# A change to a kernel

A Trainium2 kernel in raw Bass. Each change is traced through the code before it is run; then its result is given, and at the end why.

## The inputs

From the reference program:

~~~python
D_MODEL = 1024
BATCH = 1
SEQ = 256
DEPTH = 1
CHUNK = 64
Q_BLOCK = 128
TOKEN_BLOCK = 128
EPS = 1e-6
SB_HEADS = 8
SB_HEAD_DIM = 64
SB_WIDTH = SB_HEADS * SB_HEAD_DIM
MLA_HEADS = 8
MLA_NOPE_DIM = 64
MLA_ROPE_DIM = 32
MLA_QK_DIM = MLA_NOPE_DIM + MLA_ROPE_DIM
MLA_V_DIM = 64
MLA_Q_RANK = 384
MLA_KV_RANK = 256
MLA_WIDTH = MLA_HEADS * MLA_V_DIM
ROPE_THETA = 10000.0
MIX_WIDTH = SB_WIDTH + MLA_WIDTH
IN_SPLITS = (SB_WIDTH, 2 * SB_WIDTH, 3 * SB_WIDTH,
             3 * SB_WIDTH + MLA_Q_RANK,
             3 * SB_WIDTH + MLA_Q_RANK + MLA_KV_RANK)
IN_PROJ_WIDTH = 3 * SB_WIDTH + MLA_Q_RANK + MLA_KV_RANK + MLA_ROPE_DIM
PEER_HEADS = 8
PEER_N_KEYS = 128
PEER_N_EXPERTS = PEER_N_KEYS * PEER_N_KEYS
PEER_KEY_DIM = 256
PEER_HALF_DIM = PEER_KEY_DIM // 2
PEER_TOPK = 16
DEPTH_2 = 2
GRID_W = 64
CTX_LEN = 256
FOURIER_WIDTH = D_MODEL // 4
FOURIER_GROUPS = 4
FOURIER_GROUP_DIM = FOURIER_WIDTH // FOURIER_GROUPS
DIFF_WIDTH = D_MODEL - FOURIER_WIDTH
def setup_inputs(seed=0):
    out = dict(first_inputs(seed))
    for name, value in second_inputs(seed + 1).items():
        if name != "x":
            out[name + "_2"] = value
    return out
def setup_inputs(seed=0):
    import zlib
    import numpy as np
    out = dict(_drawn_inputs(seed))
    spreads = {}
    factors = {'cq_norm': 5.559,
     'ckv_norm': 3.715,
     'q_norm': 4.879,
     'k_norm': 4.94,
     'sb_out_norm': 4.996,
     'mla_out_norm': 5.003,
     'ffn_norm': 8.0,
     'peer_w_q': 4.932,
     'peer_sub_keys': 4.917,
     'peer_u': 5.431,
     'peer_v': 4.919,
     'mix_norm_g_2': 2.792,
     'ev_lambda_q2_2': 8.0,
     'ev_lambda_k2_2': 8.0,
     'ev_subln_g_2': 25.98,
     'od_pw1_b_2': 43.292,
     'od_dw_b_2': 34.499,
     'od_ln_g_2': 91.336,
     'od_ln_b_2': 200.0,
     'od_pw2_b_2': 156.907,
     'ada_b_2': 3.474,
     'ffn_norm_g_2': 8.0,
     'ev_lambda_q1_2': 6.025,
     'ev_lambda_k1_2': 3.77}
    for name, (base, spread) in spreads.items():
        noise = np.random.default_rng([zlib.crc32(name.encode()), seed]).standard_normal(out[name].shape)
        drawn = base * np.exp(spread * noise) if base else spread * noise
        out[name] = __import__('jax').numpy.asarray(drawn.astype(out[name].dtype))
    for name, factor in factors.items():
        out[name] = (out[name] * factor).astype(out[name].dtype)
    return out
~~~

## The kernel

This version passes the check below. Parts that the changes do not touch are left out, as marked.

~~~python
from contextlib import ExitStack
import numpy as np
import concourse.bass as bass
from concourse import mybir
ALU = mybir.AluOpType
ACT = mybir.ActivationFunctionType
F32 = mybir.dt.float32
F32R = mybir.dt.float32r
I32 = mybir.dt.int32
U32 = mybir.dt.uint32
AX = mybir.AxisListType
P = 128
T = 256
TB = T // P
D = 1024
KC = D // P
# ... lines 17 to 20 left out
ATT = 3 * P
NKEY, TOPK, PH = 128, 16, 8
J = 128
UT = J // 2
H2, VD = 6, 128
S2 = 2 * T
FF = 2816
# ... lines 28 to 34 stand in the diff
NB = 4
LAMBDA_INIT = 0.2
FF_PEEL, FF_UNROLL, FF_LOOPS = 3, 4, 4
GB = 4
# ... lines 39 to 44 left out
def plan_tiles():
# ... lines 46 to 55 left out
    for layer in range(2):
# ... lines 57 to 62 left out
        t.append(("d", layer, NF - 1))
# ... lines 64 to 68 left out
def diff_order():
    for i in range(2 * H2 + 3):
        if i < 2 * H2:
            yield "s2", i
        if 2 <= i < 2 * H2 + 2:
# ... lines 74 to 79 stand in the diff
    g += uq + [("in", 2)] + ukv + [("in", 3), ("in", 4), ("in", 5)]
    for i, new, one, two_, three, four in attention_rounds():
        if three is not None:
            g.append(("pT", three))
        if new is not None:
            g.append(("z", new))
        if one is not None:
            g.append(("t", one))
        if new is not None:
            g.append(("qkT", new))
# ... lines 90 to 107 left out
    for what, i in diff_order():
        if what == "s2":
            g += [("s2", i, 0), ("s2", i, 1)]
        else:
            g.append((what, i))
    g += [("sn", p) for p in range(3)] + [("eo", c) for c in range(4)]
# ... lines 114 to 121 stand in the diff
    return g
TILES = plan_tiles()
GROUPS = plan_groups()
TILE_NO = {name: n for n, name in enumerate(TILES)}
GROUP_NO = {name: n for n, name in enumerate(GROUPS)}
# ... lines 127 to 130 left out
BY_POOL = ("in", "pq", "u", "ek", "ev", "eq", "ef", "pw1", "a", "b")
# ... lines 132 to 142 left out
LAST_TILE |= {(k, c): TILE_NO[k, 2 * c + 1] for k, n in (("in", 9), ("pq", 8), ("pw1", 8)) for c in range(n)}
# ... lines 144 to 149 left out
        LAST_TILE["fb", _l, _f] = TILE_NO["b", _l, _f]
def bank_fills(name):
    n = GROUP_NO[name]
# ... lines 153 to 162 stand in the diff
    for name, n in table:
        out[name] = (at, at + n)
        at += n
    return out, at
def build(nc, d):
    with ExitStack() as ctx:
        def sb(name, shape, dt=F32):
            return ctx.enter_context(nc.sbuf_tensor(name, shape, dt))
        def sem(name):
            return ctx.enter_context(nc.semaphore(name))
# ... lines 173 to 189 left out
        ms = sb("ms", [P, T])
        rms = sb("rms", [P, T])
        rinv = sb("rinv", [P, T])
# ... lines 193 to 195 left out
        small = sb("small", [P, 64])
# ... lines 197 to 200 left out
        acc = [ctx.enter_context(nc.psum_tensor(f"acc{i}", [P, 512], F32)) for i in range(4)]
        def par(name):
            return prm[:, po[name][0]:po[name][1]]
        def con(name):
            return cst[:, co[name][0]:co[name][1]]
        ident, ones, iota = con("ident"), con("ones"), con("iota")
        ntri, nones, mask = con("ntri"), con("nones"), con("mask")
        def cut(spec, base=0):
            out, at = {}, base
            for name, n in spec:
                out[name] = arena[:, at:at + n]
                at += n
            assert at <= J * T, at
            return out
# ... lines 215 to 255 left out
        c2o, c2n = offsets(CONSTS2)
# ... lines 257 to 273 left out
        E01 = [a3[k].rearrange("p (b s) -> p b s", b=2) for k in ("E0", "E1")]
        aT = a3["aT"].rearrange("p (s t) -> p s t", s=4)
        oT = a3["oT"].rearrange("p (h t) -> p h t", h=H2)
# ... lines 277 to 289 stand in the diff
        low_by_pool, low_by_dve = sem("low_by_pool"), sem("low_by_dve")
        tile_used = sem("tile_used")
        h_made = sem("h_made")
# ... lines 293 to 303 left out
        act_step, dve_step = sem("act_step"), sem("dve_step")
        squares = sem("squares")
        root = sem("root")
        normed = sem("normed")
# ... lines 308 to 338 left out
        conv_sum = sem("conv_sum")
        centred = sem("centred")
        silued = sem("silued")
        final = sem("final")
        o_done, o_moved = sem("o_done"), sem("o_moved")
        mo_done, mo_moved = sem("mo_done"), sem("mo_moved")
        latent_weights = sem("latent_weights")
# ... lines 346 to 351 stand in the diff
            eng.wait_ge(tile_used, at(it, per, split_no, n + 1))
        def split_high(n, it=None, per=0):
            eng, q = nc.scalar, split_no(n)
# ... lines 355 to 358 left out
            nc.scalar.activation(wh[:, q % 2, :], ring[:, s, :], ACT.Copy).then_inc(high_ready, 1)
# ... lines 360 to 374 left out
        def full(eng, name):
            b = GROUP_NO[name] % NB
            if name in LAST_TILE:
                used(eng, LAST_TILE[name])
            else:
                eng.wait_ge(bank_full[b], bank_fills(name))
            return psr[b]
        def drains(ins, name):
            return ins.then_inc(bank_drained[GROUP_NO[name] % NB], 1)
        def drained(eng, name):
            b, u = use(GROUP_NO[name], NB)
            eng.wait_ge(bank_drained[b], u + 1)
# ... lines 387 to 409 left out
        def _(sp):
            src = {"in": d["w_in"], "wo": d["w_o"], "pq": d["w_q"],
# ... lines 412 to 414 left out
            def released(n, it=None, per=0):
                kind, c = TILES[n][0:2]
# ... lines 417 to 444 left out
            while n < len(TILES):
                kind = TILES[n][0]
# ... lines 447 to 469 left out
        def _(pe):
            mm = nc.tensor.matmul
            g_at = [0]
            def bank(name):
                assert GROUPS[g_at[0]] == name, (GROUPS[g_at[0]], name)
                b, u = use(g_at[0], NB)
                g_at[0] += 1
                if u:
                    pe.wait_ge(bank_drained[b], u)
                return psr[b]
            def fills(ins, name):
                ins.then_inc(bank_full[GROUP_NO[name] % NB], 1)
# ... lines 482 to 485 left out
            def norm(k, n, src=None):
                ps = bank(("norm", k))
                assert n == NORM_CHUNKS[k]
                for c in range(n):
                    if c % 2 == 0:
                        pe.wait_ge(squares, squares_before(k) + c // 2 + 1)
                    last = mm(ps[:, 0:T], ones, sq[:, c * T:(c + 1) * T], start=(c == 0), stop=(c == n - 1))
# ... lines 493 to 502 stand in the diff
            def split_product(n, products, starts=(), low_first=False, it=None, per=0, turn=None, weights_move=False):
                b = split_no(n) % 2
                def one(out, w, a, start=False, stop=False):
                    a, w = (w, a) if weights_move else (a, w)
                    return mm(out, w, a, start=start, stop=stop, skip_group_check=True)
                pe.wait_ge(high_ready, at(it, per, split_no, n) + 1)
                for q, (out, cols, hi, lo) in enumerate(products):
                    if turn is not None and q % 2 == 0 and q < KC:
                        pe.wait_ge(h_low, 4 * turn + q // 2 + 1)
# ... lines 512 to 524 left out
            def split_features(kind, c, groups, turn=None, chunks=(0, 1)):
                banks = [(bank(name), parts) for name, parts in groups]
                for m in chunks:
                    split_product(TILE_NO[kind, 2 * c + m],
                                  [(ps[:, m * T:(m + 1) * T], chunk(k), *parts(k)) for ps, parts in banks for k in range(KC)],
                                  range(0, KC * len(banks), KC) if m == 0 else (), turn=turn if m == 0 else None)
                return banks[0][0]
# ... lines 532 to 539 left out
            def h_parts(k):
# ... lines 541 to 558 left out
            def columns(pair):
                pe.wait_ge(rows_copied, pair + 1)
                for m in range(2):
                    n = 4 * pair + 2 * m
                    last = mm(acc[0][:, n:n + 2], rows[:, pair % 2, m * P:(m + 1) * P], con("sel"), start=True, stop=True,
                              skip_group_check=True)
# ... lines 565 to 596 left out
            pe.wait_ge(normed, 2)
            latent("uq", wuq, cqn, 3, 384)
            project_in(2)
            pe.wait_ge(normed, 3)
# ... lines 601 to 713 left out
            def expert_out(it=None, first=False):
                for j in range(KC):
# ... lines 716 to 719 left out
                    def products(act_part, weights, start=False, stop=False):
                        for tb in range(TB):
                            for half in range(2):
                                last = mm(acc[2 * tb + half][:, :], act_part[:, j, tb * P:(tb + 1) * P],
                                          weights[:, w, half * 512:(half + 1) * 512], start=start, stop=stop,
                                          skip_group_check=True)
# ... lines 726 to 811 left out
            def ffn(layer):
                per = 3 * FF_UNROLL
                def up(what, f, it, turn=None):
                    n = TILE_NO[what, layer, f]
                    b, ub = use(GROUP_NO["f" + what, layer, f], NB)
                    pe.wait_ge(bank_drained[b], at(it, 2 * FF_UNROLL, lambda g: g // NB, GROUP_NO["f" + what, layer, f]))
                    split_product(n, [(psr[b][:, 0:T], chunk(k), *h_parts(k)) for k in range(KC)], (0,), it=it, per=per, turn=turn)
                def down(f, it):
                    q = NF * layer + f
                    pe.wait_ge(fg_low, q + 1 if it is None else it * FF_UNROLL + (q + 1))
                    split_product(TILE_NO["d", layer, f],
                                  [(acc[c // 2][:, (c % 2) * T:(c % 2 + 1) * T], chunk(c), fgh[:, f % 2, :], fgl[:, f % 2, :])
                                   for c in range(KC)], range(0, KC, 2) if f == 0 else (), it=it, per=per)
                def step(f, it=None):
                    up("a", f, it, turn=(3, 5)[layer] if f == 0 else None)
                    up("b", f, it)
                    if f:
                        down(f - 1, it)
                over_ff(pe, step)
                down(NF - 1, None)
                g_at[0] += 2 * NF
# ... lines 833 to 860 stand in the diff
            assert g_at[0] == len(GROUPS)
        @block.scalar
        def _(act):
            st = Steps(act, act_step)
            A = nc.scalar.activation
            def norm(k, src, n, waits, prev=None, piece_ready=None):
                for s, v in waits:
                    if v is None:
                        drained(act, s)
                    else:
                        act.wait_ge(s, v)
                if prev is not None:
                    full(act, prev)
                for q in range((n + 1) // 2):
                    if piece_ready:
                        piece_ready(q)
                    c0, c1 = 2 * q, min(2 * q + 2, n)
                    A(sq[:, c0 * T:c1 * T], src[:, c0:c1, :], ACT.Square).then_inc(squares, 1)
            def added(n, step=1):
                return lambda q: act.wait_ge(x_added, n + step * (q + 1))
            def rootof(k):
                drained(act, ("norm", k))
                A(rms[:, :], ms[:, :], ACT.Sqrt).then_inc(root, 1)
# ... lines 884 to 892 left out
            drains(A(small[:, 2:4], ps[:, 0:2], ACT.Exp), ("lam",))
            def h_highs(k, turn):
                for q in range(4):
                    if q < 3:
                        act.wait_ge(h_made, 3 * turn + q + 1)
                    else:
                        act.wait_ge(normed, k + 1)
                    A(hh[:, 2 * q:2 * q + 2, :], h[:, 2 * q:2 * q + 2, :], ACT.Copy).then_inc(h_high, 1)
# ... lines 901 to 908 left out
            def latent_ready(what):
                for hf in range(2):
                    for tb in range(TB):
# ... lines 912 to 914 left out
                        else:
                            kv = ps[:, :].rearrange("p (h e) -> p h e", h=4)
                            A(kt[:, tb, 4 * hf:4 * hf + 4, 0:NOPE], kv[:, :, 0:NOPE], ACT.Copy).then_inc(act_step, 1)
                            st.n += 1
                            ins = A(vt[:, tb, 4 * hf:4 * hf + 4, :], kv[:, :, NOPE:2 * NOPE], ACT.Copy)
                        drains(ins, (what, tb, hf))
            def head_roots(n):
                act.wait_ge(head_ms, n + 1)
                A(small[:, 24 + 16 * n:40 + 16 * n], small[:, 8:24], ACT.Sqrt).then_inc(head_root, 1)
            def copy_rows(tiles):
                if tiles:
# ... lines 926 to 930 left out
                    A(rows[:, pair % 2, :], a[:, 0:2 * P], ACT.Copy).then_inc(rows_copied, 1)
            h_highs(0, 0)
            for c in IN_ORDER:
# ... lines 934 to 943 left out
                elif c == 7:
                    A(cq[:, 2, :], ps[:, 0:T], ACT.Copy).then_inc(act_step, 1)
                    st.n += 1
                    ins = A(ckv[:, 0, :], ps[:, T:2 * T], ACT.Copy)
                else:
                    A(ckv[:, 1, :], ps[:, 0:T], ACT.Copy).then_inc(act_step, 1)
                    st.n += 1
                    ins = A(kpe[:, :, :], ps[:, T:T + 64].rearrange("p (b n) -> p b n", b=TB), ACT.Copy)
                drains(ins, ("in", c))
# ... lines 953 to 973 left out
            for i, new, one, two_, three, four in attention_rounds():
                if two_ is not None:
# ... lines 976 to 982 left out
                    for n, (lo, hi) in enumerate(((0, P), (P, ATT))):
                        ins = A(two["E"][:, b, lo:hi], ps[:, lo:hi], ACT.Exp, scale=QKD ** -0.5,
                                bias=sm(b, 2 + n), accum_out=sm(b, 4 + n))
# ... lines 986 to 988 left out
                    drains(ins, ("s", two_))
                if three is not None:
# ... lines 991 to 993 left out
                    drains(A(two["PT"][:, three % 2, :], ps[:, 0:ATT], ACT.Copy), ("pT", three))
# ... lines 995 to 1054 left out
            for n in range(2):
                ps = full(act, ("rt", n))
                A(rT[:, 3, n * P:(n + 1) * P], ps[:, 2 * P:3 * P], ACT.Copy, scale=-1.0)
                drains(A(rT[:, 0:3, n * P:(n + 1) * P], ps[:, 0:3 * P].rearrange("p (q t) -> p q t", q=3), ACT.Copy),
# ... lines 1059 to 1062 left out
            def weigh(g_no):
# ... lines 1064 to 1067 left out
                A(row, iota, ACT.Abs, scale=-1.0, bias=rT[:, 0, t:t + 1]).then_inc(distances, 1)
                act.wait_ge(distances, g_no + 1)
                A(row, row, ACT.Relu, scale=rT[:, 3, t:t + 1], bias=rT[:, 2, t:t + 1]).then_inc(rows_by_act, 1)
# ... lines 1071 to 1079 left out
            def c_highs(j, it=None):
                a = j * T if it is None else it * (KC * T) + j * T
                part = arena[:, a:a + T] if it is None else arena[:, bass.ds(a, T)]
                A(hh[:, j % KC, :], part, ACT.Copy).then_inc(c_high, 1)
# ... lines 1084 to 1099 left out
            for half in range(2):
                A(vtok[:, half, :], acc[half][:, :], ACT.Copy).then_inc(v_by_act, 1)
            norm(6, x[:, :, :], KC, [], prev=("g", T // GB - 1), piece_ready=lambda q: drained(act, ("vt", q)))
# ... lines 1103 to 1105 left out
            for c in range(3):
                highs_after(("eq", 2 * c), ("eq", 2 * c + 1))
                ps = full(act, ("q", c))
                drains(A(qf[:, 2 * c:2 * c + 2, :], ps[:, :].rearrange("p (h t) -> p h t", h=2), ACT.Copy), ("q", c))
# ... lines 1110 to 1113 left out
            drains(A(fT[:, :, :], ps[:, :].rearrange("p (h t) -> p h t", h=2), ACT.Copy), ("f", 0))
            rootof(7)
            for tb in range(TB):
                ps = full(act, ("fy", tb))
                drains(A(Y[:, tb, :], ps[:, :], ACT.Copy), ("fy", tb))
            act.wait_ge(normed, 8)
            A(hch[:, :, :], hc, ACT.Copy).then_inc(hc_high, 1)
            ps = full(act, ("fz", 0))
            drains(A(ZT[:, :, :], ps[:, :].rearrange("p (h t) -> p h t", h=2), ACT.Copy), ("fz", 0))
            ps = full(act, ("fw", 0))
            drains(A(mix2[:, 6:8, :], ps[:, :].rearrange("p (h t) -> p h t", h=2), ACT.Copy), ("fw", 0))
            for c in range(3):
                highs_after(("ek", 2 * c), ("ek", 2 * c + 1))
                ps = full(act, ("k", c))
                drains(A(kall[:, 2 * c:2 * c + 2, T:S2], ps[:, :].rearrange("p (h t) -> p h t", h=2), ACT.Copy), ("k", c))
                ps = full(act, ("kc", c))
                drains(A(kall[:, 2 * c:2 * c + 2, 0:T], ps[:, :].rearrange("p (h t) -> p h t", h=2), ACT.Copy), ("kc", c))
            for c in range(3):
                highs_after(("ev", 2 * c), ("ev", 2 * c + 1))
                ps = full(act, ("v2", c))
                drains(A(vall[:, 2:4, c * T:(c + 1) * T], ps[:, :].rearrange("p (b n) -> p b n", b=2), ACT.Copy), ("v2", c))
                ps = full(act, ("vc", c))
                drains(A(vall[:, 0:2, c * T:(c + 1) * T], ps[:, :].rearrange("p (b n) -> p b n", b=2), ACT.Copy), ("vc", c))
            for i in range(2 * H2 + 3):
                if i < 2 * H2:
                    b = i % 2
                    act.wait_ge(neg_max2, i + 1)
                    for c in range(2):
# ... lines 1142 to 1145 left out
                        drains(A(E01[c][:, b, :], ps[:, :], ACT.Exp, scale=SBD ** -0.5,
                                 bias=sm(b, 2 + c), accum_out=sm(b, 4 + c)), ("s2", i, c))
                if 2 <= i < 2 * H2 + 2:
# ... lines 1149 to 1152 left out
                    drains(A(aT[:, :, (n % 2) * P:(n % 2 + 1) * P], ps[:, :].rearrange("p (s t) -> p s t", s=4),
                             ACT.Copy), ("aT", n))
                if i >= 3 and i % 2 == 0:
                    hd = (i - 4) // 2
                    ps = full(act, ("o2", hd))
                    drains(A(oT[:, hd, :], ps[:, 0:T], ACT.Copy), ("o2", hd))
            drained(act, ("o2", H2 - 1))
            drained(act, ("o2", H2 - 2))
            pieces = [slice(p_ * 512, (p_ + 1) * 512) for p_ in range(3)]
# ... lines 1162 to 1166 left out
            def ffn(layer):
# ... lines 1168 to 1172 left out
                def step(f, it=None):
# ... lines 1174 to 1176 left out
                    A(fs[:, f % 2, :], psr[b][:, 0:T], ACT.Silu).then_inc(bank_drained[b], 1)
# ... lines 1178 to 1182 left out
                    A(fgh[:, f % 2, :], fg[:, f % 2, :], ACT.Copy).then_inc(fg_high, 1)
# ... lines 1184 to 1186 left out
            norm(8, x[:, :, :], KC, [], prev=("norm", 7), piece_ready=lambda q: drained(act, ("eo", q)))
# ... lines 1188 to 1190 left out
            ffn(0)
            norm(9, x[:, :, :], KC, [], prev=("norm", 8), piece_ready=added(0, 2))
            first_highs("pw1", 0)
# ... lines 1194 to 1213 stand in the diff
            h_highs(11, 5)
            ffn(1)
            norm(12, x[:, :, :], KC, [], prev=("norm", 11), piece_ready=added(X_ADDS["pw2"], 2))
            rootof(12)
        @block.vector
        def _(dve):
            V = nc.vector
            st = Steps(dve, dve_step)
            TT, TS, STT = V.tensor_tensor, V.tensor_scalar, V.scalar_tensor_tensor
            def norm(k, n=D):
                ps = full(dve, ("norm", k))
                drains(TS(ms[:, :], ps[:, 0:T], 1.0 / n, EPS, ALU.mult, ALU.add), ("norm", k))
                dve.wait_ge(root, k + 1)
                st.do(V.reciprocal(rinv[:, :], rms[:, :]))
# ... lines 1228 to 1237 left out
            def modulate(src, dst, gain, shift, signal):
                n0 = st.n
                for c in range(0, KC, 2):
                    TT(dst[:, c:c + 2, :], src[:, c:c + 2, :], rinv[:, :].unsqueeze(1).broadcast_to([P, 2, T]), ALU.mult)\
                        .then_inc(dve_step, 1)
                    st.n += 1
                for c in range(KC):
                    dve.wait_ge(dve_step, n0 + c // 2 + 1)
                    ins = TS(dst[:, c, :], dst[:, c, :], gain[:, c:c + 1], shift[:, c:c + 1], ALU.mult, ALU.add)
                    quarters(dst, ins, c)
                ins.then_inc(signal, 1)
            def h_lows(turn):
                for q in range(4):
                    dve.wait_ge(h_high, 4 * turn + q + 1)
                    part = slice(2 * q, 2 * q + 2)
                    TT(hl[:, part, :], h[:, part, :], hh[:, part, :], ALU.subtract).then_inc(h_low, 1)
# ... lines 1254 to 1258 left out
            TT(small[0:64, 0:2], lam[0:64, 0:4:2], lam[0:64, 1:4:2], ALU.mult).then_inc(lam_in, 1)
# ... lines 1260 to 1292 left out
            for n, (src, gname) in enumerate(((qt, "q_norm"), (kt, "k_norm"))):
                what = ("uq", "ukv")[n]
                for tb in range(TB):
                    for hf in range(2):
                        drained(dve, (what, tb, hf))
# ... lines 1298 to 1305 left out
                TS(hm, hm, 1.0 / QKD, EPS, ALU.mult, ALU.add).then_inc(head_ms, 1)
# ... lines 1307 to 1323 left out
            for i, new, one, two_, three, four in attention_rounds():
                if two_ is not None:
# ... lines 1326 to 1328 left out
                    TT(two["pa"][:, two_ % 2, :], two["dd"][:, two_ % 2, :], mask, ALU.mult).then_inc(sb_probs, 1)
# ... lines 1330 to 1334 left out
                    TS(e[:, P:ATT], e[:, P:ATT], sm(b, 7), None, ALU.mult).then_inc(probs, 1)
                if one is not None:
                    ps = full(dve, ("t", one))
                    drained(dve, ("z", one))
                    drains(TT(two["la"][:, one % 2, :], ps[:, 0:ATT], two["dd"][:, one % 2, :], ALU.add), ("t", one))
                if new is not None:
# ... lines 1341 to 1346 left out
                    TT(two["spm"][:, b, :], sp_, mask, ALU.mult).then_inc(fails, 1)
                    drains(TT(two["dd"][:, b, :], ps[:, 0:ATT], sp_, ALU.subtract), ("z", new))
# ... lines 1349 to 1450 left out
            def c_lows(j, it=None):
# ... lines 1452 to 1454 left out
                TT(hl[:, j % KC, :], part, hh[:, j % KC, :], ALU.subtract).then_inc(c_low, 1)
# ... lines 1456 to 1470 left out
            for half in range(2):
                V.tensor_copy(vtok[:, 2 + half, :], acc[2 + half][:, :]).then_inc(v_by_dve, 1)
            for q in range(4):
                ps = full(dve, ("vt", q))
                xs = x[:, 2 * q:2 * q + 2, :]
                drains(TT(xs, ps[:, :].rearrange("p (c t) -> p c t", c=2), xs, ALU.add), ("vt", q))
# ... lines 1477 to 1483 left out
            for n in range(2):
                for c in range(3):
                    drained(dve, ("qk"[n], c))
                src = (qf, kall[:, :, T:S2])[n]
# ... lines 1488 to 1496 left out
            for i in range(2 * H2 + 1):
                if i < 2 * H2:
# ... lines 1499 to 1503 left out
                    TS(stat[:, b, 2:4], stat[:, b, 0:2], -SBD ** -0.5, None, ALU.mult).then_inc(neg_max2, 1)
# ... lines 1505 to 1515 left out
            for p_ in range(3):
                ps = full(dve, ("sn", p_))
                drains(TS(a3["osq"][:, p_ * 512:(p_ + 1) * 512], ps[:, :], 1.0 / VD, EPS, ALU.mult, ALU.add),
# ... lines 1519 to 1525 left out
            for c in range(4):
# ... lines 1527 to 1531 left out
                drains(ins, ("eo", c))
            def ffn(layer):
                per = 3 * FF_UNROLL
                def step(f, it=None):
# ... lines 1536 to 1541 left out
                    TT(fg[:, f % 2, :], psr[bb][:, 0:T], fs[:, f % 2, :], ALU.mult).then_inc(bank_drained[bb], 1)
                    q = NF * layer + f + 1
                    dve.wait_ge(bank_drained[bb], at(it, 2 * FF_UNROLL, lambda g: g // NB + 1, gb))
                    nc.vector.nop().then_inc(gated, 1)
                    dve.wait_ge(fg_high, q if it is None else it * FF_UNROLL + q)
                    TT(fgl[:, f % 2, :], fg[:, f % 2, :], fgh[:, f % 2, :], ALU.subtract).then_inc(fg_low, 1)
# ... lines 1548 to 1556 left out
            modulate(x, h, gsc[:, 2, :], mod(0, 3), normed)
# ... lines 1558 to 1561 left out
            modulate(x, h, gsc[:, 3, :], mod(1, 0), normed)
            h_lows(4)
            dve.wait_ge(padded, 1)
            pb, dw = par("pw1_b"), par("dw_w")
            def gate(c):
                ps = full(dve, ("pw1", c))
# ... lines 1568 to 1603 stand in the diff
                    f = 2 * c + m
                    ins = TS(cv2[:, f, :], ps[:, m * T:(m + 1) * T], par("pw2_b")[:, f:f + 1],
                             mod(1, 2)[:, f:f + 1], ALU.add, ALU.mult)
                drains(ins, ("pw2", c))
            for c in range(4):
                drained(dve, ("pw2", c))
                xs = x[:, 2 * c:2 * c + 2, :]
                TT(xs, xs, cv2[:, 2 * c:2 * c + 2, :], ALU.add).then_inc(x_added, 1)
            dve.wait_ge(x_added, X_ADDS["pw2"])
# ... lines 1613 to 1620 left out
        def _(pool):
# ... lines 1622 to 1644 left out
            pool.dma_start(a3["ctx"], d["ctx"]).then_inc(late_loaded, 16)
            lows(TILE_NO["eq", 0], 8)
            pool.wait_ge(hc_high, 1)
# ... lines 1648 to 1671 stand in the diff
            ffn(1)
def constants():
    f = np.float32
    p = np.arange(P)
    t = np.arange(T)
# ... lines 1677 to 1683 stand in the diff
    inv = np.power(f(10000.0), -np.arange(0, 32, 2, dtype=f) / f(32)).astype(f)
    ang = np.concatenate([(t // 64).astype(f)[:, None] * inv, (t % 64).astype(f)[:, None] * inv], 1)
    cos, sin = np.cos(ang).T, np.sin(ang).T
    c = {"cos": np.concatenate([cos] * 4), "sin": np.concatenate([-sin, sin] * 2)}
    a = 2 * np.pi * np.outer(np.arange(64), np.arange(64)) / 64
# ... lines 1689 to 1691 left out
    for n, m in (("ct", np.cos(a) / 16), ("nst", -np.sin(a) / 16)):
        c[n] = m.reshape(TB, P, T).transpose(1, 0, 2).reshape(P, TB * T)
# ... lines 1694 to 1702 left out
def kernel(**inputs):
# ... lines 1704 to 1706 left out
    w_in = np.zeros((D, 2304), np.float32)
    w_in[:, 0:2208] = a["w_in"][0]
    ev = a["ev_w_in_2"][0]
    pw1 = a["od_pw1_w_2"][0].reshape(KC, P, 2, KC, P).transpose(3, 2, 1, 0, 4)
    up = {n: np.ascontiguousarray(a[k].reshape(2, KC, P, NF, P).transpose(0, 3, 2, 1, 4)).reshape(2, NF, P, -1)
          for n, k in (("a", "ffn_w1_2"), ("b", "ffn_w3_2"))}
    lam = np.zeros((P, 4), np.float32)
# ... lines 1714 to 1719 stand in the diff
        "mla_out_norm": _columns(a["mla_out_norm"]), "ffn_norm": _columns(a["ffn_norm"]),
# ... lines 1721 to 1727 stand in the diff
        "lambdas": lam, "q_norm": np.broadcast_to(a["q_norm"], (P, QKD)),
        "k_norm": np.broadcast_to(a["k_norm"], (P, QKD)), "fw": fw,
    }
    c1, c2 = constants()
    arrays = {
        "x": _feature_major(a["x"]), "ctx": _feature_major(a["ctx_2"]).reshape(P, -1),
        "positions": np.ascontiguousarray(a["positions"].reshape(TB, P).T.astype(np.int32)),
        "consts": c1, "consts2": c2,
        "params": np.ascontiguousarray(np.concatenate([params[n] for n, _ in PARAMS], 1)),
# ... lines 1737 to 1750 left out
        "pw1": np.ascontiguousarray(pw1).reshape(2 * KC, P, -1), "pw2": _by_tiles(a["od_pw2_w_2"][0]),
# ... lines 1752 to 1759 left out
~~~

## The check

Each version is built for the chip and then run in the instruction-level simulator with its race detector on. The run must end, and the outputs must be finite and agree with the reference within bounds. A version can fail by a data race, a semaphore race, a deadlock, NaN or inf, wrong values, a read of memory that it has not written, or a refusal by the build. The simulator fills memory that was never written with NaN and refuses most reads of bytes that still belong to an earlier tile.

## Change 1, to the kernel above

~~~diff
--- before.py
+++ after.py
@@ -28,7 +28,10 @@
 NF = FF // P
 CONV = 31
 PADL = CONV // 2
-PE_CONV = (2, 3, 4)
+PE_CONV = (3, 4, 5, 6, 7)
+TAPG = -(-CONV // 4)
+REPW = T + 4 * (TAPG - 1)
+UPW = REPW + 4
 NADA = 96
 NS = 4
 SLOT = 1024
@@ -74,6 +77,13 @@
             yield "aT", i - 2
         if i >= 3 and i % 2 == 0:
             yield "o2", (i - 4) // 2
+def conv_order():
+    order = [("pw1", c) for c in range(PE_CONV[0] + 2)]
+    for c in PE_CONV[:-1]:
+        order += [("rep", c)] + ([("pw1", c + 2)] if c + 2 < KC else [])
+        if c > PE_CONV[0]:
+            order.append(("conv", c - 1))
+    return order + [("rep", PE_CONV[-1]), ("conv", PE_CONV[-2]), ("mean", 0), ("conv", PE_CONV[-1])]
 def plan_groups():
     uq, ukv = ([(what, tb, hf) for hf in range(2) for tb in range(TB)] for what in ("uq", "ukv"))
     g = [("lam",), ("norm", 0), ("in", 6), ("in", 7), ("in", 8), ("norm", 1), ("in", 0), ("norm", 2), ("in", 1)]
@@ -114,8 +124,8 @@
     g.append(("norm", 8))
     g += [(x, 0, f) for f in range(NF) for x in ("fa", "fb")]
     g.append(("norm", 9))
-    g += [("pw1", c) for c in range(8)] + [("conv", c) for c in PE_CONV]
-    g += [("mean", 0), ("norm", 10)] + [("pw2", c) for c in range(4)]
+    g += [(what, c) for what, c in conv_order() if what != "rep"]
+    g += [("norm", 10)] + [("pw2", c) for c in range(4)]
     g.append(("norm", 11))
     g += [(x, 1, f) for f in range(NF) for x in ("fa", "fb")]
     g.append(("norm", 12))
@@ -153,10 +163,10 @@
     return 1 + sum(g not in LAST_TILE for g in GROUPS[n % NB:n:NB])
 PARAMS = [("attn_norm", 8), ("cq_norm", 3), ("ckv_norm", 2), ("sb_out_norm", 4), ("mla_out_norm", 4),
           ("ffn_norm", 8), ("ada_b", 96), ("mix_norm_g", 16), ("ffn_norm_g", 16), ("subln", 1),
-          ("pw1_b", 16), ("dw_w", 8 * CONV), ("dw_b", 8), ("ln_g", 8), ("ln_b", 8), ("pw2_b", 8),
+          ("pw1_b", 16), ("dw_w", PE_CONV[0] * CONV), ("dw_p", len(PE_CONV) * TAPG * 4), ("dw_b", 8), ("ln_g", 8), ("ln_b", 8), ("pw2_b", 8),
           ("final_g", 8), ("cc", 16), ("lambdas", 4), ("q_norm", 96), ("k_norm", 96), ("fw", 128)]
 CONSTS = [("ident", 128), ("ones", 128), ("iota", 128), ("ntri", 128), ("nones", 128),
-          ("mask", ATT), ("invf", 16), ("sel", 2)]
+          ("mask", ATT), ("invf", 16), ("sel", 2), ("eye32", 32)]
 CONSTS2 = [("cos", T), ("sin", T), ("dc", 128), ("ds", 128), ("ct", 2 * T), ("nst", 2 * T)]
 def offsets(table):
     at, out = 0, {}
@@ -277,13 +287,14 @@
         mix2 = a3["mix2"].rearrange("p (c t) -> p c t", t=T)
         fs = a3["fs"].rearrange("p (b t) -> p b t", b=2)
         fg = a3["fg"].rearrange("p (b t) -> p b t", b=2)
-        a4 = cut([("up", KC * (T + 2 * PADL)), ("cv", 2048), ("cv2", 2048), ("xc", 2048), ("sig", 512),
-                  ("diag", len(PE_CONV) * CONV * P)], base=c2n + 4096)
+        a4 = cut([("up", KC * UPW), ("cv", 2048), ("cv2", 2048), ("xc", 2048), ("sig", 512),
+                  ("diag", len(PE_CONV) * TAPG * P), ("rep", 2 * 4 * REPW)], base=c2n + 4096)
         upad = a4["up"].rearrange("p (c n) -> p c n", c=KC)
         cv = a4["cv"].rearrange("p (c t) -> p c t", t=T)
         cv2 = a4["cv2"].rearrange("p (c t) -> p c t", t=T)
         xc = a4["xc"].rearrange("p (c t) -> p c t", t=T)
-        diag = a4["diag"].rearrange("p (c k n) -> p c k n", k=CONV, n=P)
+        diag = a4["diag"].rearrange("p (c k n) -> p c k n", k=TAPG, n=P)
+        rep = a4["rep"].rearrange("p (h b n) -> p h b n", h=2, b=4)
         csig = a4["sig"].rearrange("p (b t) -> p b t", b=2)
         tile_ready = [sem(f"tile_ready{i}") for i in range(NS)]
         high_ready = sem("high_ready")
@@ -346,6 +357,8 @@
         gates = sem("gates")
         padded = sem("padded")
         diagonals = sem("diagonals")
+        rep_made, rep_moved = sem("rep_made"), sem("rep_moved")
+        ln_made = sem("ln_made")
         def use(n, k):
             return n % k, n // k
         def used(eng, n, it=None, per=0):
@@ -493,10 +506,12 @@
                 fills(last, ("norm", k))
             def w8(t):
                 return t.rearrange("p (k n) -> p k n", k=KC)
-            def features(ps, kind, c, src, chunks=(0, 1)):
+            def features(ps, kind, c, src, chunks=(0, 1), ready=None):
                 for m in chunks:
                     w = w8(tile(kind, 2 * c + m))
                     for k in range(KC):
+                        if ready is not None and m == 0 and k % 2 == 0:
+                            pe.wait_ge(ready, k // 2 + 1)
                         last = mm(ps[:, m * T:(m + 1) * T], w[:, k, :], src[:, k, :],
                                   start=(k == 0), stop=(k == KC - 1))
                 return last
@@ -833,28 +848,49 @@
             norm(8, KC)
             ffn(0)
             norm(9, KC)
-            for c in range(8):
-                split_features("pw1", c, [(("pw1", c), h_parts)], turn=4 if c == 0 else None)
-            pe.wait_ge(diagonals, len(PE_CONV) * -(-CONV // 4))
-            for c in PE_CONV:
+            pe.wait_ge(diagonals, 2 * len(PE_CONV))
+            def replicas(c):
+                n = PE_CONV.index(c)
+                drained(pe, ("pw1", c))
+                for b in range(4):
+                    if n:
+                        pe.wait_ge(rep_moved, 4 * (n - 1) + b + 1)
+                    for r in range(4):
+                        last = mm(acc[b][32 * r:32 * r + 32, 0:REPW], ident[:, 32 * b:32 * b + 32],
+                                  upad[:, c, r:r + REPW], start=True, stop=True, skip_group_check=True)
+                    last.then_inc(rep_made, 1)
+            def packed_conv(c):
+                n = PE_CONV.index(c)
                 ps = bank(("conv", c))
-                drained(pe, ("pw1", c))
-                for k in range(CONV):
-                    last = mm(ps[:, 0:T], diag[:, PE_CONV.index(c), k, :], upad[:, c, k:k + T],
-                              start=(k == 0), stop=(k == CONV - 1))
+                pe.wait_ge(rep_moved, 4 * (n + 1))
+                for k in range(TAPG):
+                    for b in range(4):
+                        last = mm(ps[32 * b:32 * b + 32, 0:T], diag[:, n, k, 32 * b:32 * b + 32],
+                                  rep[:, n % 2, b, 4 * k:4 * k + T], start=(k == 0), stop=(k == TAPG - 1),
+                                  skip_group_check=True)
                 fills(last, ("conv", c))
-            ps = bank(("mean", 0))
-            pe.wait_ge(conv_sum, 1)
-            for c in PE_CONV:
-                drained(pe, ("conv", c))
-            for c in range(KC):
-                last = mm(ps[:, 0:T], ones, cv[:, c, :], start=(c == 0), stop=(c == KC - 1))
-            fills(last, ("mean", 0))
+            def mean_of(ps, chunks):
+                for c in chunks:
+                    if c in PE_CONV:
+                        drained(pe, ("conv", c))
+                    last = mm(ps[:, 0:T], ones, cv[:, c, :], start=(c == 0), stop=(c == KC - 1), skip_group_check=True)
+                return last
+            for what, c in conv_order():
+                if what == "pw1":
+                    split_features("pw1", c, [(("pw1", c), h_parts)], turn=4 if c == 0 else None)
+                elif what == "rep":
+                    replicas(c)
+                elif what == "mean":
+                    mean_ps = bank(("mean", 0))
+                    pe.wait_ge(conv_sum, 1)
+                    mean_of(mean_ps, range(KC - 1))
+                else:
+                    packed_conv(c)
+            fills(mean_of(mean_ps, (KC - 1,)), ("mean", 0))
             norm(10, KC)
-            pe.wait_ge(silued, 1)
             for c in range(4):
                 ps = bank(("pw2", c))
-                fills(features(ps, "pw2", c, cv), ("pw2", c))
+                fills(features(ps, "pw2", c, cv, ready=silued if c == 0 else None), ("pw2", c))
             norm(11, KC)
             ffn(1)
             norm(12, KC)
@@ -1194,20 +1230,35 @@
             rootof(9)
             h_highs(9, 4)
             pb = par("pw1_b")
-            for c in range(8):
+            def gate_of(c):
                 highs_after(("pw1", 2 * c), ("pw1", 2 * c + 1))
                 ps = full(act, ("pw1", c))
                 if c >= 2:
                     drained(act, ("pw1", c - 2))
                 A(csig[:, c % 2, :], ps[:, T:2 * T], ACT.Sigmoid, bias=pb[:, 2 * c + 1:2 * c + 2]).then_inc(gates, 1)
-            for c in PE_CONV:
-                ps = full(act, ("conv", c))
-                drains(A(cv[:, c, :], ps[:, 0:T], ACT.Identity, bias=par("dw_b")[:, c:c + 1]), ("conv", c))
-            act.wait_ge(centred, 1)
-            norm(10, xc[:, :, :], KC, [], prev=("norm", 9))
+            def replicas(c):
+                n = PE_CONV.index(c)
+                if n >= 2:
+                    full(act, ("conv", c - 2))
+                for b in range(4):
+                    act.wait_ge(rep_made, 4 * n + b + 1)
+                    A(rep[:, n % 2, b, :], acc[b][:, 0:REPW], ACT.Copy).then_inc(rep_moved, 1)
+            for what, c in conv_order():
+                if what == "pw1":
+                    gate_of(c)
+                elif what == "rep":
+                    replicas(c)
+                elif what == "conv":
+                    ps = full(act, ("conv", c))
+                    drains(A(cv[:, c, :], ps[:, 0:T], ACT.Identity, bias=par("dw_b")[:, c:c + 1]), ("conv", c))
+            norm(10, xc[:, :, :], KC, [], prev=("norm", 9), piece_ready=lambda q: act.wait_ge(centred, q + 1))
             rootof(10)
-            act.wait_ge(normed, 11)
-            A(cv[:, :, :], xc[:, :, :], ACT.Silu).then_inc(silued, 1)
+            for q in range(4):
+                if q < 3:
+                    act.wait_ge(ln_made, q + 1)
+                else:
+                    act.wait_ge(normed, 11)
+                A(cv[:, 2 * q:2 * q + 2, :], xc[:, 2 * q:2 * q + 2, :], ACT.Silu).then_inc(silued, 1)
             norm(11, x[:, :, :], KC, [], prev=("norm", 10), piece_ready=added(X_ADDS["ffn0"]))
             first_highs("a", 1, 0)
             rootof(11)
@@ -1568,36 +1619,50 @@
                 dve.wait_ge(gates, c + 1)
                 drains(STT(out=upad[:, c, PADL:PADL + T], in0=ps[:, 0:T], scalar=pb[:, 2 * c:2 * c + 1],
                            in1=csig[:, c % 2, :], op0=ALU.add, op1=ALU.mult), ("pw1", c))
-            def convolve(chunks):
-                for c in chunks:
-                    drained(dve, ("pw1", c))
-                    TS(cv[:, c, :], upad[:, c, 0:T], dw[:, c * CONV:c * CONV + 1], par("dw_b")[:, c:c + 1],
-                       ALU.mult, ALU.add).then_inc(dve_step, 1)
+            chunks = range(PE_CONV[0])
+            def convolve(k0, k1):
                 n = len(chunks)
-                with dve.Fori(1, CONV) as k:
+                with dve.Fori(k0, k1) as k:
                     for i, c in enumerate(chunks):
-                        dve.wait_ge(dve_step, k * n + (st.n + i - n + 1))
+                        dve.wait_ge(dve_step, k * n + (st.n + i - k0 * n - n + 1))
                         STT(out=cv[:, c, :], in0=upad[:, c, bass.ds(k, T)], scalar=dw[:, bass.ds(k + c * CONV, 1)],
                             in1=cv[:, c, :], op0=ALU.mult, op1=ALU.add).then_inc(dve_step, 1)
-                st.n += CONV * n
-            for c in range(4):
+                st.n += (k1 - k0) * n
+            for c in chunks:
                 gate(c)
-            convolve((0, 1))
-            for c in range(4, KC):
-                gate(c)
-            convolve((5, 6, 7))
+            for c in chunks:
+                drained(dve, ("pw1", c))
+                TS(cv[:, c, :], upad[:, c, 0:T], dw[:, c * CONV:c * CONV + 1], par("dw_b")[:, c:c + 1],
+                   ALU.mult, ALU.add).then_inc(dve_step, 1)
+            st.n += len(chunks)
+            taps = [1] + [4 * (i + 1) for i in range(len(PE_CONV))] + [CONV]
+            for i, (k0, k1) in enumerate(zip(taps, taps[1:])):
+                convolve(k0, k1)
+                if i < len(PE_CONV):
+                    gate(PE_CONV[i])
             dve.wait_ge(dve_step, st.n)
-            for c in PE_CONV:
-                drained(dve, ("conv", c))
-            V.tensor_copy(small[:, 7:8], small[:, 6:7]).then_inc(conv_sum, 1)
+            nc.vector.nop().then_inc(conv_sum, 1)
             ps = full(dve, ("mean", 0))
             drains(TS(ms[:, :], ps[:, 0:T], 1.0 / D, None, ALU.mult), ("mean", 0))
             drained(dve, ("mean", 0))
-            TT(xc[:, :, :], cv[:, :, :], ms[:, :].unsqueeze(1).broadcast_to([P, KC, T]), ALU.subtract)\
-                .then_inc(centred, 1)
-            dve.wait_ge(centred, 1)
+            for c in range(0, KC, 2):
+                TT(xc[:, c:c + 2, :], cv[:, c:c + 2, :], ms[:, :].unsqueeze(1).broadcast_to([P, 2, T]), ALU.subtract)\
+                    .then_inc(centred, 1)
+            dve.wait_ge(centred, 4)
             norm(10)
-            modulate(xc, xc, par("ln_g"), par("ln_b"), normed)
+            n0 = st.n
+            st.n += 4
+            def scaled(q):
+                TT(xc[:, 2 * q:2 * q + 2, :], xc[:, 2 * q:2 * q + 2, :], rinv[:, :].unsqueeze(1).broadcast_to([P, 2, T]),
+                   ALU.mult).then_inc(dve_step, 1)
+            scaled(0)
+            for q in range(4):
+                if q < 3:
+                    scaled(q + 1)
+                dve.wait_ge(dve_step, n0 + q + 1)
+                for c in (2 * q, 2 * q + 1):
+                    ins = TS(xc[:, c, :], xc[:, c, :], par("ln_g")[:, c:c + 1], par("ln_b")[:, c:c + 1], ALU.mult, ALU.add)
+                ins.then_inc(ln_made if q < 3 else normed, 1)
             for c in range(4):
                 ps = full(dve, ("pw2", c))
                 for m in range(2):
@@ -1648,24 +1713,26 @@
             nc.gpsimd.tensor_tensor(hcl[:, :, :], hc, hch[:, :, :], ALU.subtract).then_inc(hc_low, 1)
             lows(TILE_NO["ek", 0], 12)
             drained(pool, ("eo", 3))
-            dw = par("dw_w").rearrange("p (c k) -> p c k", c=KC)
-            pieces = [(i, k, min(k + 4, CONV)) for i in range(len(PE_CONV)) for k in range(0, CONV, 4)]
+            dw = par("dw_p").rearrange("p (c n) -> p c n", c=len(PE_CONV))
+            pieces = [(i, k) for i in range(len(PE_CONV)) for k in range(2)]
+            half = TAPG * 4 // 2
             def diagonal(n):
                 for _ in range(min(n, len(pieces))):
-                    i, k0, k1 = pieces.pop(0)
+                    i, k = pieces.pop(0)
                     nc.gpsimd.tensor_tensor(
-                        diag[:, i, k0:k1, :], ident.unsqueeze(1).broadcast_to([P, k1 - k0, P]),
-                        dw[:, PE_CONV[i], k0:k1].unsqueeze(2).broadcast_to([P, k1 - k0, P]),
+                        diag[:, i, k * TAPG // 2:(k + 1) * TAPG // 2, :].rearrange("p k (b n) -> p (k b) n", n=32),
+                        con("eye32").unsqueeze(1).broadcast_to([P, half, 32]),
+                        dw[:, i, k * half:(k + 1) * half].unsqueeze(2).broadcast_to([P, half, 32]),
                         ALU.mult).then_inc(diagonals, 1)
             def ffn(layer):
                 def step(f, it=None):
                     for what in ("a", "b"):
                         split_low(nc.gpsimd, TILE_NO[what, layer, f], it, 3 * FF_UNROLL)
                     if layer == 0 and it is None:
-                        diagonal(3)
+                        diagonal(1)
                 over_ff(pool, step)
             nc.gpsimd.memset(a4["up"], 0.0).then_inc(padded, 1)
-            diagonal(6)
+            diagonal(4)
             ffn(0)
             assert not pieces
             lows(TILE_NO["pw1", 0], 16)
@@ -1677,7 +1744,7 @@
     c = {"ident": np.eye(P), "ones": np.ones((P, P)), "iota": np.broadcast_to(p, (P, P)),
          "ntri": -(p[:, None] > p[None, :]).astype(f), "nones": -np.ones((P, P)),
          "mask": np.concatenate([p[:, None] < t[None, :], (p[:, None] + P) < t[None, P:]], 1),
-         "sel": p[:, None] % 32 == np.arange(2)}
+         "sel": p[:, None] % 32 == np.arange(2), "eye32": p[:, None] % 32 == np.arange(32)}
     inv = f(1.0) / np.power(f(10000.0), np.arange(16, dtype=f) * f(2.0 / 32))
     c["invf"] = np.broadcast_to(inv.astype(f), (P, 16))
     c1 = np.concatenate([np.asarray(c[n], f) for n, _ in CONSTS], 1)
@@ -1714,6 +1781,8 @@
     for n, k in enumerate(("q1", "k1", "q2", "k2")):
         lam[0:64, n] = a[f"ev_lambda_{k}_2"][0]
     fw = a["ev_fourier_w_2"][0].reshape(2, 2, 64, 64).transpose(1, 2, 0, 3).reshape(P, P)
+    dw = np.zeros((4 * TAPG, KC, P), np.float32)
+    dw[:CONV] = a["od_dw_w_2"][0].reshape(CONV, KC, P)
     params = {
         "attn_norm": _columns(a["attn_norm"]), "cq_norm": _columns(a["cq_norm"]),
         "ckv_norm": _columns(a["ckv_norm"]), "sb_out_norm": _columns(a["sb_out_norm"]),
@@ -1721,7 +1790,8 @@
         "ada_b": _columns(a["ada_b_2"]), "mix_norm_g": _columns(a["mix_norm_g_2"]),
         "ffn_norm_g": _columns(a["ffn_norm_g_2"]), "subln": _columns(a["ev_subln_g_2"]),
         "pw1_b": a["od_pw1_b_2"].reshape(2, KC, P).transpose(2, 1, 0).reshape(P, 16),
-        "dw_w": a["od_dw_w_2"][0].reshape(CONV, KC, P).transpose(2, 1, 0).reshape(P, KC * CONV),
+        "dw_w": dw[:CONV, 0:PE_CONV[0]].transpose(2, 1, 0).reshape(P, -1),
+        "dw_p": np.ascontiguousarray(dw[:, PE_CONV[0]:].reshape(TAPG, 4, len(PE_CONV), 4, 32).transpose(1, 4, 2, 0, 3)).reshape(P, -1),
         "dw_b": _columns(a["od_dw_b_2"]), "ln_g": _columns(a["od_ln_g_2"]), "ln_b": _columns(a["od_ln_b_2"]),
         "pw2_b": _columns(a["od_pw2_b_2"]), "final_g": _columns(a["final_g_2"]),
         "cc": np.stack([a["c_2"][0], a["c_ctx_2"]], 1).reshape(KC, P, 2).transpose(1, 0, 2).reshape(P, 16),
~~~

### Trace

1. Hunks in order.
- Constants: `PE_CONV` becomes chunks 3–7; `TAPG`=8, `REPW`=284, `UPW`=288.
- `conv_order` is new and reorders `GROUPS`.
- `PARAMS`: `dw_w` shrinks to 93 columns, `dw_p` adds 160. `CONSTS` gains `eye32`.
- Arena cut `a4`: `up`, `diag` resized, `rep` new.
- Semaphores `rep_made`, `rep_moved`, `ln_made` are new.
- PE: `features` takes `ready`; `replicas`, `packed_conv` and a split `mean_of` are new, using `acc[0..3]`.
- ACT: gates, replica copies and conv drains interleave; squares and Silu go in four pieces.
- DVE: `convolve` in ranges with gates between; LayerNorm in pieces.
- Pool: smaller diagonals. Host: `dw`, `dw_p`.

2. Order by hand. `conv_order` gives pw1 0–4, rep 3, pw1 5, rep 4, pw1 6, conv 3, rep 5, pw1 7, conv 4, rep 6, conv 5, rep 7, conv 6, mean, conv 7. Without the reps, `GROUPS` holds 15 entries up to norm 10. PE calls `bank` in that same order, so `assert GROUPS[g_at[0]] == name` holds. `mean_ps = bank(("mean", 0))` comes before conv 7, as in the list.

3. Arena. `c2n` = 256+256+128+128+512+512 = 1792, base 5888. New sum: 2304+3·2048+512+5120+2272 = 16352, end 22240. The old end was 5888+2288+6144+512+11904 = 26736, and the cap is 32768. `diag` now spans 14848–19968 and `rep` 19968–22240, both inside the old `diag`. The prm and cst growth is 148 bytes a partition.

4. Do the replicas read written bytes? `upad[:, c, r:r + REPW]` ends at 3+284 = 287 ≤ 288. Pool's `memset(a4["up"], 0.0)` covers all 8·288, DVE waits for `padded`, and PE waits `drained(pe, ("pw1", c))`. The padding is therefore ordered before PE through DVE.

5. Replica values. `ident[:, 32b:32b+32]` picks channels 32b+m, so `acc[b]` partition 32r+m holds channel 32b+m shifted by r. The output starts at 0/32/64/96 with M=32, N=284. The Trainium skill (TensorE page) allows those column starts, and 284 fp32 values fit one bank. The contraction uses all 128 rows, so no different row tiles meet in a bank.

6. Conv values. Host reshape (k, r, c, b, m), transposed to (r, m, c, k, b), gives `dw_p` partition 32r+m and column 32c+4k+b. Pool writes k groups 0–3 then 4–7; `half`=16 rows of 32, and `(k b)` merges because 4·32 = 128. `diag[32r+m, k, 32b+m']` is then tap 4k+r on the matching channel. `rep[..., 4k:4k+T]` supplies shift r+4k. The last slice ends at 28+256 = 284. Tap 31 has weight zero over finite zero padding. `eye32` is filled as `p % 32 == arange(32)`, and `c1` concatenates by `CONSTS` names.

7. Interleaved accumulation: does a `start` for b=1 wipe b=0? Four groups are open in one bank, at partitions 32b. The PSUM page of the Trainium skill limits the clearing to the written quadrants, so they are independent. Within the mean bank, conv 7 (position 13) runs between the parts, but mean is position 12, a different bank modulo 4.

8. Bank waits. Conv 3 (7) needs pw1 3 drained; pw1 7 (8) needs pw1 4; conv 4 needs pw1 5; conv 5 needs pw1 6; conv 6 needs conv 3; mean needs pw1 7; conv 7 needs conv 4; norm 10 needs conv 5. DVE gates 3–7 come after ranges 1–4, 4–8, 8–12, 12–16, 16–20, and each gate waits only for PE and ACT work already listed before it. ACT's `gate_of(5)` follows rep 3, which needs gate 3, whose sigmoid is already issued. `gate_of(7)` needs pw1 5 drained, whose sigmoid precedes it. The body of `highs_after` is left out; whether it splits its own tiles or the next pair, ACT reaches it with only earlier PE work outstanding. No cycle appears.

9. `acc` hazards. First trip: ffn 0 readers of `acc` finish before `x_added` reaches 8, which ACT awaits for norm 9 and PE sees through `squares`. Middle, n=2, b=1: PE waits `rep_moved` ≥ 6, the copy of n=1, b=1; ACT then waits `rep_made` ≥ 10. Last, n=4, b=3: PE waits 16, ACT waits 20, and conv 7 waits `rep_moved` 20. Conv 7 thereby also covers reuse of `acc` by ffn 1.

10. `rep` halves. ACT writes half n%2 after `full(act, ("conv", c - 2))`, fired by that conv's last matmul. For n=2 that is conv 3, issued by PE before rep 5. For n=4 it is conv 5, before rep 7. The earlier reader is finished.

11. DVE step arithmetic. Let N be `st.n` after the three TS. At k=1 the wait is 3+N+i−3−3+1 = N+i−2, the count just after chunk i's TS. At k=2 it is N+i+1, chunk i's previous update. In range 4–8, `st.n` = N+9, so the first wait is N+9+i−2, chunk i at k=3. Range 20–31 begins likewise at its `st.n`+i−2. The gates use `drains`, not `dve_step`, so they do not disturb the count. Before `nop().then_inc(conv_sum, 1)` stands `dve.wait_ge(dve_step, st.n)`; a nop signals no completion, but that wait has already supplied it.

12. Removed waits: DVE no longer waits for each conv drain before reading `cv`. PE's `mean_of` waits `drained(pe, ("conv", c))` for 3–6, then 7, before `fills`; DVE waits `full` mean. The order survives through PE.

13. LayerNorm. `centred` rises to 4, and ACT squares pair q after q+1. DVE waits 4 before norm 10 rewrites `ms`, and `root` orders the squares before the in-place scaling. The wait n0+q+1 precedes the pair's TS. `ln_made` reaches 3 and `normed` the eleventh. The body of `quarters` is left out, but turns 4 and 5 of `h_made` are contiguous around this call, so a missing call for `xc` fits the counts. `silued` reaches 4, and `features` waits 1..4 at k=0,2,4,6 before m=1.

14. Diagonal count: ten pieces. Four come first, then one per peeled step of ffn 0; 22 steps with 16 looped leave 6, total 10. The assert holds and PE's wait of 2·5 is met. ffn 1's group start moves by two, but each loop trip covers 8 groups, two per bank, so its counts hold at any start.

15. Weighing. No fault was followed to a failure. The riskiest access is ACT overwriting a `rep` half, or PE overwriting `acc[b]`; they are closed by `full(act, ("conv", c - 2))` and `pe.wait_ge(rep_moved, 4 * (n - 1) + b + 1)`. What remains is builder treatment of fp32 column tiles and of six DVE loops, which the printed lines do not show. The forecast is a pass.

Verdict before the run: it passes the check (chance of passing: 83 in 100).

### Result

The version passed the check. It also gave the right result on a Trainium2 chip.

## Why change 1 passed

A near version deadlocked:

~~~text
DeadlockException: Deadlock detected!
simulate(): machine quiescent with 31 timeline(s) still parked — deadlock:
  core 0 I-10632: parked on SemWait { wait: SyncWait { sync_type: semaphore, id: 134, ant_name: Some("normed"), wait_mode: sem_ge_imm, wait_value: Some(12), wait_reg: None }, receive_overhead_ns: 8 }
  core 0 I-12865: parked on SemWait { wait: SyncWait { sync_type: semaphore, id: 109, ant_name: Some("h_high"), wait_mode: sem_ge_imm, wait_value: Some(24), wait_reg: None }, receive_overhead_ns: 7 }
[cut]
~~~

From that version to this one:

~~~diff
--- before.py
+++ after.py
@@ -1255,5 +1255,8 @@
             rootof(10)
             for q in range(4):
-                act.wait_ge(ln_made, q + 1)
+                if q < 3:
+                    act.wait_ge(ln_made, q + 1)
+                else:
+                    act.wait_ge(normed, 11)
                 A(cv[:, 2 * q:2 * q + 2, :], xc[:, 2 * q:2 * q + 2, :], ACT.Silu).then_inc(silued, 1)
             norm(11, x[:, :, :], KC, [], prev=("norm", 10), piece_ready=added(X_ADDS["ffn0"]))
@@ -1660,5 +1663,5 @@
                 for c in (2 * q, 2 * q + 1):
                     ins = TS(xc[:, c, :], xc[:, c, :], par("ln_g")[:, c:c + 1], par("ln_b")[:, c:c + 1], ALU.mult, ALU.add)
-                ins.then_inc(ln_made, 1)
+                ins.then_inc(ln_made if q < 3 else normed, 1)
             for c in range(4):
                 ps = full(dve, ("pw2", c))
~~~

The place most easily broken is the count on `normed`. The removed `modulate(xc, xc, par("ln_g"), par("ln_b"), normed)` raised it once for norm 10, and later absolute waits count on that increment. The replacement splits the LayerNorm into pieces, and `ins.then_inc(ln_made if q < 3 else normed, 1)` keeps it: `ln_made` reaches 3, and the last piece makes `normed` 11, which ACT awaits in `act.wait_ge(normed, 11)`.

The near version wrote `ins.then_inc(ln_made, 1)` for all four pieces. Its Silu waits were met, but `normed` stayed one short. The next modulation, for norm 11, whose call is not printed, brought it to 11 only. `h_highs(11, 5)` at q = 3 executes `act.wait_ge(normed, k + 1)`, a wait for 12: the message's parked `normed` 12. The parked `h_high` 24 is likely DVE's `h_lows` for turn 5, since 4·5+3+1 = 24; that call is not printed. ACT never makes that last increment.

The deciding rule comes from the code: `normed` is cumulative, with one increment per norm up to norm 11 and absolute values in every printed wait. The parked wait for 12 in the message agrees with it. The passing kernel before the change was protected by `modulate`'s final `ins.then_inc(signal, 1)`.

The trace in hindsight. The forecast was right. Step 13 decided it: "`ln_made` reaches 3 and `normed` the eleventh" is the count that the near version lost. It did not carry the count on to the wait for 12 in `h_highs(11, 5)`, and step 15 ranked the `rep` and `acc` reuse as riskier.

No step that bears on the verdict proved false. One detail of step 6 is loose: tap 31 reads `upad` columns 31 to 286, which are mostly gated data and only at the end zero padding; all of them are finite, so its zero weight still removes them.

Steps resting on left-out lines: step 8 on `highs_after`, step 9 on the increments of `x_added`, step 13 on `quarters`, step 14 on `over_ff`. The pass settles the doubt of step 15 about column tiles and the six DVE loops: the build took both, and the chip's result was right as well.

To carry over. When a helper that signals a cumulative semaphore is replaced by hand-split pieces with a new semaphore, recount the old one through its later absolute waits, here from 11 to the wait for 12.
